# A change to a kernel

A Trainium2 kernel in raw Bass. Each change is traced through the code before it is run; then its result is given, and at the end why.

## The inputs

From the reference program:

~~~python
D_MODEL = 1024
BATCH = 1
SEQ = 512
DEPTH = 2
N_MIXERS = 2
N_RG_LAYERS = (DEPTH + 1) // 2
N_NSA_LAYERS = DEPTH // 2
RMS_EPS = 1e-6
D_FF = 4 * D_MODEL
D_RNN = D_MODEL
RG_BLOCKS = 4
RG_BLOCK_W = D_RNN // RG_BLOCKS
CONV_W = 4
RG_C = 8.0
N_HEADS = 16
HEAD_DIM = D_MODEL // N_HEADS
N_KV_GROUPS = 4
HEADS_PER_GROUP = N_HEADS // N_KV_GROUPS
CMP_LEN = 32
CMP_STRIDE = 16
CMP_RATIO = CMP_LEN // CMP_STRIDE
SLC_LEN = 64
N_SELECT = 16
WINDOW = 512
Q_BLOCK = 128
Q_COLS = N_HEADS * HEAD_DIM
KV_COLS = N_KV_GROUPS * HEAD_DIM
GATE_COLS = 3 * N_HEADS
NSA_IN_COLS = Q_COLS + 6 * KV_COLS + GATE_COLS
ALIBI_MAX = 8.0
NEG_INF = -1e30
FORCE_BONUS = 1e4
CHUNK = 64
D_FF_2 = 2816
NORM_EPS = 1e-6
A_HEADS = 4
A_QK_DIM = 64
A_V_DIM = 2 * A_QK_DIM
A_WIDTH = A_HEADS * A_V_DIM
A_COLS = 3 * A_WIDTH
B_HEAD_DIM = 64
B_WIDTH = D_MODEL - A_WIDTH
B_HEADS = B_WIDTH // B_HEAD_DIM
B_DECAY_RANK = 64
B_A_RANK = 64
B_GATE_RANK = 128
B_VRES_RANK = 32
B_LN_EPS = 64e-5
C_HEADS = 4
def setup_inputs(seed=0):
    out = dict(first_inputs(seed))
    for name, value in second_inputs(seed + 1).items():
        if name != "x":
            out[name + "_2"] = value
    return out
def setup_inputs(seed=0):
    import zlib
    import numpy as np
    out = dict(_drawn_inputs(seed))
    spreads = {}
    factors = {'rg_b_a': 34.253,
     'rg_b_x': 8.0,
     'nsa_b_gate': 8.0,
     'nsa_pe_k': 64.0,
     'nsa_pe_v': 5.154,
     'rwkv_w_up_2': 6.517}
    for name, (base, spread) in spreads.items():
        noise = np.random.default_rng([zlib.crc32(name.encode()), seed]).standard_normal(out[name].shape)
        drawn = base * np.exp(spread * noise) if base else spread * noise
        out[name] = __import__('jax').numpy.asarray(drawn.astype(out[name].dtype))
    for name, factor in factors.items():
        out[name] = (out[name] * factor).astype(out[name].dtype)
    return out
~~~

## The kernel

This version passes the check below. Parts that the changes do not touch are left out, as marked.

~~~python
from contextlib import ExitStack
import math
import concourse.bass as bass
from concourse import mybir
F32 = mybir.dt.float32
F32R = mybir.dt.float32r
ACT = mybir.ActivationFunctionType
ALU = mybir.AluOpType
AX = mybir.AxisListType
P = 128
S = 512
D = 1024
KT = D // P
QT = S // P
CH = 2048
# ... lines 16 to 25 left out
def build(nc, a, out):
    ctx = ExitStack()
    with ctx:
        def sb(name, shape, dt=F32):
            return ctx.enter_context(nc.sbuf_tensor(name, shape, dt))
        def sem(name):
            return ctx.enter_context(nc.semaphore(name))
        x = sb("x", [P, KT, S])
        raw = sb("raw", [P, 2, CH])
        whi = sb("whi", [P, 2, CH], F32R)
        wlo = sb("wlo", [P, 2, CH], F32R)
        split_zone = sb("split_zone", [P, 24 * S])
        zone = nc.sbuf_base - 24 * S * 4
        h_hi = nc.alloc_sbuf_tensor_at("h_hi", [P, KT, S], F32R, offset=zone)
        h_lo = nc.alloc_sbuf_tensor_at("h_lo", [P, KT, S], F32R, offset=zone + 8 * S * 4)
        u_hi = nc.alloc_sbuf_tensor_at("u_hi", [P, 4, S], F32R, offset=zone + 16 * S * 4)
        u_lo = nc.alloc_sbuf_tensor_at("u_lo", [P, 4, S], F32R, offset=zone + 20 * S * 4)
        fsum = sb("fsum", [P, KT, S])
        tmp = sb("tmp", [P, 8, S])
        ident = sb("ident", [P, P])
        ones = sb("ones", [P, P])
        par = sb("par", [P, 3, P])
        eps = sb("eps", [P, 4])
        rstd = sb("rstd", [P, S])
        rstat = sb("rstat", [P, 2 * QT])
# ... lines 51 to 56 stand in the diff
        hi_ready = sem("hi_ready")
        lo_ready = sem("lo_ready")
        tiles_out = sem("tiles_out")
        done = {k: sem(f"{k}_done") for k in ("pe", "act", "dve", "pool")}
# ... lines 61 to 66 left out
        gate_done = sem("gate_done")
        prod_done = sem("prod_done")
        uhi_done = sem("uhi_done")
        ulo_done = sem("ulo_done")
        added = sem("added")
        silu_done = sem("silu_done")
        scaled = sem("scaled")
# ... lines 74 to 84 left out
        n_lo = sem("n_lo")
        tail_a = sem("tail_a")
        f_sqa = sem("f_sqa")
        f_scaled_a, x_new_a = sem("f_scaled_a"), sem("x_new_a")
# ... lines 89 to 94 stand in the diff
        s_pool = sem("s_pool")
        def at(c, i, k):
            return c if i is None else i * k + c
        def chain(ins):
# ... lines 99 to 106 left out
        stream = []
        where = {}
        def cols(w, c, n=256, kt=KT):
            return w.rearrange("(k p) n -> p k n", p=P)[:, :, c:c + n]
        def whole(k, n):
            return lambda slot: raw[:, slot, 0:k * n].rearrange("p (k n) -> p k n", k=k)
        def add_chunks(name, srcs, outs):
            where[name] = len(stream)
            for src in srcs:
                stream.append(([(whole(src.shape[1], src.shape[2]), src)], outs))
# ... lines 117 to 123 stand in the diff
        rg_in, rg_out = a["rg_w_in"][0], a["rg_w_out"][0]
        nsa_in, nsa_out = a["nsa_w_in"][0], a["nsa_w_out"][0]
        even_in, even_out = a["even_w_in_2"][0], a["even_w_out_2"][0]
        odd_in, odd_out = a["odd_w_in_2"][0], a["odd_w_out_2"][0]
        NG1 = DFF // 256
        NG2 = DFF2 // 256
        FFN = {}
        def mlp(i):
            up = a["mlp_w_up"][i].rearrange("(k p) (c n) -> c p k n", p=P, n=256)
            down = a["mlp_w_down"][i].rearrange("(c k p) n -> c p k n", k=2, p=P)
            return dict(gu=1, groups=NG1, w=[up], down=down, swiglu=False, dst=x)
        def swi(l, i):
            w = a["ffn_wgu_2"][l, i]
            g = w[:, 0:DFF2].rearrange("(k p) (c n) -> c p k n", p=P, n=256)
# ... lines 138 to 143 stand in the diff
            return par[:, sec, i:i + 1]
        PLAN = [("setup",), ("norm", None, 0, PG["mix"]), ("rg",), ("norm", None, 0, PG["ffn"]), ("ffn", "f0")]
        FFN["f0"] = mlp(0)
        PLAN += [("norm", None, 0, PG["mix"] + KT), ("nsa",), ("norm", None, 0, PG["ffn"] + KT), ("ffn", "f1")]
        FFN["f1"] = mlp(1)
        owed = ("x", 0, PG["final"], 1.0)
# ... lines 150 to 160 left out
        for step in PLAN:
# ... lines 162 to 210 left out
        before = [0]
        landed = []
        for n, (parts, outs) in enumerate(stream):
            before.append(before[-1] + outs)
            landed.append((landed[n - 2] if n > 1 else 0) + 16 * (1 if parts is None else len(parts)))
        TOTAL = len(stream)
        ffn_base, k = {}, 0
        for step in PLAN:
            if step[0] == "ffn":
                ffn_base[step[1]] = k
# ... lines 221 to 226 stand in the diff
            if stage and (always or (kinds[stage] not in ("norm", "post", "store")
                                     and kinds[stage - 1] != "norm")):
                for k in ("pe", "act", "dve", "pool"):
# ... lines 230 to 232 left out
        def load_chunk(e, n, i, dn, dt, src=None):
            parts = stream[n][0] if src is None else [(whole(src.shape[1], src.shape[2]), src)]
            if n >= 2:
                e.wait_ge(lo_ready, at(n - 1, i, dn))
            for dst, s in parts:
                e.dma_start(dst(n % 2), s).then_inc(loaded[n % 2], 16)
        def act_hi(e, n, i=None, dn=0, dt=0):
            if i is None and n >= TOTAL:
                return
            e.wait_ge(loaded[n % 2], at(landed[n], i, dn * 8))
            if n >= 2:
                e.wait_ge(tiles_out, at(before[n - 1], i, dt))
            e.activation(whi[:, n % 2, :], raw[:, n % 2, :], ACT.Copy).then_inc(hi_ready, 1)
        def dve_lo(e, n, i=None, dn=0, dt=0):
            if i is None and n >= TOTAL:
                return
            e.wait_ge(hi_ready, at(n + 1, i, dn))
            e.tensor_tensor(wlo[:, n % 2, :], raw[:, n % 2, :], whi[:, n % 2, :].bitcast(F32),
                            ALU.subtract).then_inc(lo_ready, 1)
# ... lines 252 to 255 left out
        def pe_chunk(pe, n, kt, mt, hi, lo, outs, free=None, i=None, dn=0, k0=0, first=True, last=True, off=0, ready=True):
            s = n % 2
            if ready:
                pe.wait_ge(lo_ready, at(n + 1, i, dn))
            for m in range(mt):
# ... lines 261 to 266 left out
                ins.then_inc(tiles_out, 1)
        def pe_rows(pe, n, half, outs, free=None, behind=None):
            s = n % 2
            pe.wait_ge(lo_ready, n + 1)
            for t in range(QT):
                if free and half == 0:
                    free(t)
                for k in range(4):
                    c = slice(k * S, k * S + S)
                    q = slice(t * P, t * P + P)
                    g = 4 * half + k
                    pe.matmul(outs(t), h_hi[:, g, q], whi[:, s, c], start=g == 0, stop=False)
                    pe.matmul(outs(t), h_hi[:, g, q], wlo[:, s, c], start=False, stop=False)
                    ins = pe.matmul(outs(t), h_lo[:, g, q], whi[:, s, c], start=False, stop=g == KT - 1)
# ... lines 281 to 300 stand in the diff
                for g in (3, 4):
                    gu(g, n_gu(g), i, 2 * per, dt)
                    dn(g - 1, n_dn(g - 1), i, 2 * per, dt)
            for g in range(2 * turns + 1, G):
                gu(g, n_gu(g), None, 0, 0)
# ... lines 306 to 313 stand in the diff
                for c, w in enumerate(f["w"]):
                    load_chunk(e, n + c, i, dn, dt, w[at(g, i, 2)])
            def down(g, n, i, dn, dt):
                load_chunk(e, n, i, dn, dt, f["down"][at(g, i, 2)])
            ffn_walk(e, name, gu, down)
        def pe_ffn(pe, name, stage):
            f, b, bs = FFN[name], ffn_base[name], swi_base[name]
            def gu(g, n, i, dn, dt):
                half = 4 * (g % 2)
                for c in range(f["gu"]):
                    def free(m):
                        pe.wait_ge(added, at(8 * (b + g) + 2 * c + m - 3, i, 16))
                        if g == 1 and f["swiglu"] and 2 * c + m == 1:
                            pe_sum(pe, stage)
                        if g == 1 and 2 * c + m == 3:
                            pe.wait_ge(n_root, norm_no[stage])
                    if g == 0:
# ... lines 331 to 336 stand in the diff
                pe.wait_ge(ulo_done, at(2 * (b + g) + 2, i, 4))
                def free(m):
                    if m > 3:
                        pe.wait_ge(added, at(8 * (b + g) + m + 5, i, 16))
                pe_chunk(pe, n, 2, 8, u_hi, u_lo, lambda m: pbank[half + m % 4][:, :], free, i, dn, k0=2 * (g % 2))
# ... lines 342 to 348 stand in the diff
                    for j in range(2):
                        e.wait_ge(gate_done, at(2 * (b + g) + j + 1, i, 4))
                        e.activation(tmp[:, j, :], tmp[:, j, :], ACT.Silu).then_inc(silu_done, 1)
                for j in range(2):
                    u = 2 * (g % 2) + j
                    e.wait_ge(*((prod_done, at(2 * (bs + g) + j + 1, i, 4)) if f["swiglu"] else
                                (gate_done, at(2 * (b + g) + j + 1, i, 4))))
                    if g > 0:
                        e.wait_ge(tiles_out, at(after_down(name, g - 2), i, dt))
                    if f["swiglu"]:
                        e.activation(u_hi[:, u, :], tmp[:, 2 + j, :], ACT.Copy).then_inc(uhi_done, 1)
                    else:
                        if g > 0:
                            e.wait_ge(ulo_done, at(2 * (b + g - 1) + j + 1, i, 4))
# ... lines 363 to 391 stand in the diff
                    if f["swiglu"]:
                        if g > 0:
                            e.wait_ge(prod_done, at(2 * (bs + g - 1) + j + 1, i, 4))
                        ins = e.tensor_tensor(tmp[:, j, :], pbank[half + j][:, :], rstd[:, :], ALU.mult)
                    else:
                        if g > 0:
                            e.wait_ge(uhi_done, at(2 * (b + g - 1) + j + 1, i, 4))
                        ins = e.scalar_tensor_tensor(tmp[:, j, :], pbank[half + j][:, :], 0.0, rstd[:, :], ALU.max,
                                                     ALU.mult)
                    ins.then_inc(gate_done, 1)
                if f["swiglu"]:
                    if g > 0:
# ... lines 404 to 427 stand in the diff
                    src = pbank[half + m % 4]
                    if f["swiglu"] and g == 0:
                        e.tensor_copy(dst[:, m, :], src[:, :]).then_inc(added, 1)
                    elif final and m == KT - 1 and not early_lo(stage):
                        e.tensor_tensor(dst[:, m, LEFT], dst[:, m, LEFT], src[:, LEFT], ALU.add).then_inc(tail_a, 1)
                        e.tensor_tensor(dst[:, m, RIGHT], dst[:, m, RIGHT], src[:, RIGHT], ALU.add).then_inc(added, 1)
                    else:
                        e.tensor_tensor(dst[:, m, :], dst[:, m, :], src[:, :], ALU.add).then_inc(added, 1)
                    if final and early_lo(stage) and m >= 2:
# ... lines 437 to 445 stand in the diff
        TOKENS = ("nsa", "even", "odd")
        def final(e, stage, k):
            kind = PLAN[stage - 1][0]
            if kind == "setup":
                e.wait_ge(added, k + 1)
            elif kind == "ffn":
                name = PLAN[stage - 1][1]
                e.wait_ge(added, 8 * (ffn_base[name] + FFN[name]["groups"]) + k + 1)
            elif kind in ("rg", "nsa", "even"):
                e.wait_ge(out_taken, KT * sum(s_[0] in ("rg", "nsa", "even") for s_ in PLAN[:stage - 1]) + k + 1)
# ... lines 456 to 464 left out
        def owed_bank(stage, part):
            swiglu = PLAN[stage - 1][0] == "ffn" and FFN[PLAN[stage - 1][1]]["swiglu"]
# ... lines 467 to 469 left out
        def act_hi_piece(e, stage, q):
            n = ends[stage - 1] + 1
            e.wait_ge(loaded[n % 2], landed[n])
            e.wait_ge(tiles_out, before[n - 1])
            e.activation(piece(whi, n, q), piece(raw, n, q), ACT.Copy).then_inc(hi_ready if q == 3 else w_hi, 1)
        def dve_lo_piece(e, stage, q):
            n = ends[stage - 1] + 1
            if q == 3:
                e.wait_ge(hi_ready, n + 1)
            else:
                e.wait_ge(w_hi, 3 * owed_no[stage] + q + 1)
            e.tensor_tensor(piece(wlo, n, q), piece(raw, n, q), piece(whi, n, q).bitcast(F32), ALU.subtract)\
                .then_inc(lo_ready if q == 3 else w_lo, 1)
        def square(e, src, k, taken, n, signal):
            if k >= 3:
                e.wait_ge(taken, n + max(1, k - 3))
            e.activation(tmp[:, 4 + k % 3, :], src[:, k, :], ACT.Square).then_inc(signal, 1)
        def act_high_tile(e, stage, k):
            sec, g0 = PLAN[stage][2:4]
            e.activation(h_hi[:, k, :], x[:, k, :], ACT.Copy, scale=gain(sec, g0 + k)).then_inc(n_hi, 1)
        def act_owed(e, stage, chain):
# ... lines 491 to 498 left out
            e.activation(tmp[:, 4 + k % 3, LEFT], src[:, k, LEFT], ACT.Square).then_inc(f_sqa, 1)
            final(e, stage, k)
            e.activation(tmp[:, 4 + k % 3, RIGHT], src[:, k, RIGHT], ACT.Square).then_inc(f_sq, 1)
            for i, part in enumerate((LEFT, RIGHT)):
                e.wait_ge(f_sum, 2 * j + i + 1)
                chain(e.activation(rstd[:, part], owed_bank(stage, part), ACT.Ln, bias=eps[:, 0:1], scale=1.0 / D))
                e.activation(rstd[:, part], rstd[:, part], ACT.Exp, scale=-0.5).then_inc(f_root, 1)
        def act_norm(e, stage, chain):
            j = norm_no[stage]
            kind = PLAN[stage - 1][0]
            if PLAN[stage][1] is not None:
                act_owed(e, stage, chain)
                sec, g0 = PLAN[stage][2:4]
                e.wait_ge(x_new_a, owed_no[stage] + 1)
                e.activation(h_hi[:, 0, LEFT], x[:, 0, LEFT], ACT.Copy, scale=gain(sec, g0)).then_inc(n_hi_a, 1)
                act_hi_piece(e, stage, 0)
                for k in range(KT):
                    e.wait_ge(x_new, KT * owed_no[stage] + k + 1)
                    if k == 0:
                        e.activation(h_hi[:, 0, RIGHT], x[:, 0, RIGHT], ACT.Copy, scale=gain(sec, g0)).then_inc(n_hi, 1)
# ... lines 519 to 522 left out
                    e.activation(fsum[:, k, :], x[:, k, :], ACT.Square).then_inc(n_sq, 1)
# ... lines 524 to 529 left out
            elif kind == "setup":
# ... lines 531 to 539 left out
                for k in range(KT):
                    e.activation(fsum[:, k, :], x[:, k, :], ACT.Square).then_inc(n_sq, 1)
            else:
# ... lines 543 to 547 left out
                e.wait_ge(tiles_out, before[ends[stage - 1]])
# ... lines 549 to 574 left out
        def walks_two(stage):
            return PLAN[stage + 1][0] != "ffn" or FFN[PLAN[stage + 1][1]]["swiglu"]
        def pool_owed(e, stage):
            j = owed_no[stage]
            for k in range(1, 5):
                e.wait_ge(f_sq, KT * j + k + 1)
# ... lines 581 to 590 stand in the diff
                for k in range(1, 4):
                    e.wait_ge(n_sq, k + 1)
                    if k > 1:
                        e.wait_ge(n_add, k - 1)
                    e.tensor_tensor(acc, fsum[:, 0, :] if k == 1 else acc, fsum[:, k, :], ALU.add)\
                        .then_inc(n_add, 5 if k == 3 else 1)
                return
            for k in range(1, KT):
                e.wait_ge(n_sq, KT * j + k + 1)
                if k > 1:
                    e.wait_ge(n_add, 7 * j + k - 1)
                e.tensor_tensor(acc, tmp[:, 4, :] if k == 1 else acc, tmp[:, 4 + k % 3, :], ALU.add).then_inc(n_add, 1)
        def pe_owed(pe, stage):
            j = owed_no[stage]
            for part in (LEFT, RIGHT):
# ... lines 606 to 616 left out
                pe.matmul(out, ones[:, :], tmp[:, 5, part], start=False, stop=True).then_inc(f_sum, 1)
            if PLAN[stage][0] == "norm":
                n = ends[stage - 1]
                pe.wait_ge(lo_ready, n + 1)
# ... lines 621 to 636 left out
        def lo_tile(e, stage, k):
            sec, g0 = PLAN[stage][2:4]
            e.wait_ge(n_hi, KT * norm_no[stage] + k + 1)
            e.scalar_tensor_tensor(h_lo[:, k, :], x[:, k, :], gain(sec, g0 + k), h_hi[:, k, :].bitcast(F32),
                                   ALU.mult, ALU.subtract).then_inc(n_lo, 1)
        def dve_owed_tile(e, stage, k, chain, then=None):
            kind, sec, g0, scale = PLAN[stage][1]
# ... lines 644 to 649 left out
            e.scalar_tensor_tensor(tmp[:, k % 4, :], fsum[:, k, :], gain(sec, g0 + k), rstd[:, :],
                                   ALU.mult, ALU.mult).then_inc(f_scaled, 1)
# ... lines 652 to 656 left out
        def dve_owed_first(e, stage):
            kind, sec, g0, scale = PLAN[stage][1]
            j, f = owed_no[stage], kind == "f"
            nsec, n0 = PLAN[stage][2:4]
            def scaled_part(part):
                if f:
                    e.scalar_tensor_tensor(tmp[:, 0, part], fsum[:, 0, part], gain(sec, g0), rstd[:, part],
                                           ALU.mult, ALU.mult).then_inc(f_scaled_a if part == LEFT else f_scaled, 1)
            def new_part(part):
                done = x_new_a if part == LEFT else x_new
                if f:
                    e.wait_ge(*((f_scaled_a, j) if part == LEFT else (f_scaled, KT * (j - 1) + 1)))
# ... lines 669 to 728 left out
        def pe_first(pe, n, stage, both=True):
            owed = PLAN[stage - 1][1] is not None
            def part(c, k, cut=slice(0, S)):
                s = (n + c) % 2
                if c == 1 and owed and k % 2 == 0:
                    pe.wait_ge(*((lo_ready, n + 2) if k == 6 else (w_lo, 3 * owed_no[stage - 1] + k // 2 + 1)))
                elif k == 0 and not (c == 1 and owed):
                    pe.wait_ge(lo_ready, n + c + 1)
                if cut == LEFT:
                    pe.wait_ge(n_lo_a, owed_no[stage - 1] + 1)
                elif c == 0:
                    pe.wait_ge(n_lo, KT * norm_no[stage - 1] + k + 1)
                for m in range(2):
                    w = k * 256 + m * P
                    ins = three(pe, pbank[2 * c + m][:, cut], whi[:, s, w:w + P], wlo[:, s, w:w + P], h_hi[:, k, cut],
                                h_lo[:, k, cut], k == 0 and cut != RIGHT, k == KT - 1)
                    if k == KT - 1:
                        ins.then_inc(tiles_out, 1)
# ... lines 747 to 878 left out
        def dve_out(e, name, add, stage=None):
# ... lines 880 to 920 left out
        def pe_rg(pe, stage):
            n0 = where["rg_in"]
# ... lines 923 to 943 left out
            for c in range(4):
                def free(m):
                    pe.wait_ge(rg_sig, 8 + 2 * c + m + 1)
# ... lines 947 to 960 left out
        def act_rg(e, chain):
# ... lines 962 to 984 left out
            n0 = where["rg_in"]
# ... lines 986 to 1053 left out
        def dve_rg(e, stage, chain):
            n0, ng, ny = where["rg_in"], where["rg_gates"], where["rg_y"]
# ... lines 1056 to 1217 left out
        for n_ in range(STEPS + 1):
# ... lines 1219 to 1311 left out
        def pe_nsa(pe, stage):
# ... lines 1313 to 1337 left out
            n0 = where["nsa_in"]
            t = 0
            for c in range(10):
                def free(m):
                    if t + m >= 8:
                        pe.wait_ge(na_ev, t + m - 7)
                    if c == 7:
                        pe.wait_ge(*((na_gate, 1) if m == 0 else (na_act, 4)))
# ... lines 1346 to 1390 left out
            def values(n, g):
# ... lines 1392 to 1399 left out
                for k in GROUPS[g]:
                    for hd in range(2):
                        G = 2 * (j // 4) + hd
# ... lines 1403 to 1466 left out
        def act_nsa(e, chain):
            n0 = where["nsa_in"]
# ... lines 1469 to 1556 left out
        def dve_nsa(e, stage, chain):
            n0 = where["nsa_in"]
# ... lines 1559 to 1726 left out
        def pool_even_early(e, chain):
            e.dma_start(lamv, a["diff_lam_2"].rearrange("a l d -> a (l d)").broadcast_to([P, 4 * HD]))\
                .then_inc(small_in, 16)
            chain(e.iota(ddist, pattern=[[1, S]], base=-3 * P, channel_multiplier=-1,
                         allow_small_or_imprecise_dtypes=True))
            chain(e.tensor_scalar(dbias[0], ddist, 0.0, 2.0, ALU.min, MUL))
            chain(e.tensor_tensor(ddist, dbias[0], ddist, ALU.subtract))
            chain(e.memset(ddist[0:RCH, S - RCH:S], BIG))
            for h in range(A_H):
                e.tensor_scalar(dbias[h], ddist, 2.0 ** (-8.0 / A_H * (h + 1)), None, MUL)\
                    .then_inc(dbias_pool, 1)
# ... lines 1738 to 1776 left out
        def pe_even(pe, stage):
            n0 = where["even_a"]
            t = 0
            for c in range(6):
                def free(m):
                    if t + m >= 8:
                        pe.wait_ge(ev_q, t + m - 7)
                    if c == 2 and m == 1:
                        pe_sum(pe, stage)
# ... lines 1786 to 1876 left out
        def act_even(e, chain):
            n0 = where["even_a"]
# ... lines 1879 to 1957 left out
        def dve_even(e, stage, chain):
            n0 = where["even_a"]
# ... lines 1960 to 2494 left out
        def do_fr(e, ins, name, p, chain=True):
# ... lines 2496 to 2498 left out
        def do_bk(e, ins, name, p, chain=True):
# ... lines 2500 to 2679 left out
        def pool_odd_early(e, chain):
            chain(e.iota(rdist, pattern=[[1, S]], base=0, channel_multiplier=-1,
                         allow_small_or_imprecise_dtypes=True))
            chain(e.tensor_scalar(rk[:, 0, :], rdist, 0.0, 2.0, ALU.min, MUL))
            chain(e.tensor_tensor(rdist, rk[:, 0, :], rdist, ALU.subtract))
            e.tensor_copy(rdist[:, 0:1], rdist[:, 0:1]).then_inc(od_pool, 1)
# ... lines 2686 to 2802 left out
        def dve_odd(e, stage, chain):
# ... lines 2804 to 2810 left out
            def take_g(h, n, t):
                for m in range(2):
# ... lines 2813 to 2815 left out
                    e.tensor_tensor(rg[:, t + m, :], pbank[t + m][:, :], rstd[:, :], MUL).then_inc(od_g, 1)
                dve_lo(e, n + 2)
            def low_y(h, t):
                e.wait_ge(od_act, C_H + 10 * h + 2 * t + 1)
                e.tensor_tensor(u_lo[:, t, :], ry[:, t, :], u_hi[:, t, :].bitcast(F32), ALU.subtract).then_inc(od_dve, 1)
# ... lines 2821 to 2825 left out
            for h in range(C_H):
# ... lines 2827 to 2848 left out
                for c, n in enumerate(wo):
                    for m in range(4):
                        e.wait_ge(tiles_out, before[n] + m + 1)
# ... lines 2852 to 2882 left out
        def _(pool):
            chain = Chain(pool, pool_step)
            for stage, step in enumerate(PLAN):
# ... lines 2886 to 2892 left out
                elif step[0] == "even":
                    pool_even(pool, chain)
                elif step[0] == "odd":
# ... lines 2896 to 2912 stand in the diff
            chain = Chain(act, act_step)
            act_params(act)
            act_hi(act, 0)
            for stage, step in enumerate(PLAN):
# ... lines 2917 to 2999 left out
~~~

## The check

Each version is built for the chip and then run in the instruction-level simulator with its race detector on. The run must end, and the outputs must be finite and agree with the reference within bounds. A version can fail by a data race, a semaphore race, a deadlock, NaN or inf, wrong values, a read of memory that it has not written, or a refusal by the build. The simulator fills memory that was never written with NaN and refuses most reads of bytes that still belong to an earlier tile.

## Change 1, to the kernel above

~~~diff
--- before.py
+++ after.py
@@ -51,6 +51,15 @@
         AR = 14848
         arena = sb("arena", [P, AR])
         pbank = [ctx.enter_context(nc.psum_tensor(f"bank{i}", [P, S], F32)) for i in range(8)]
+        t_zone = nc.sbuf_base - AR * 4
+        HC = S // 2
+        th = nc.alloc_sbuf_tensor_at("th", [P, 4, 7, 2, HC], F32R, offset=t_zone)
+        th_raw = nc.alloc_sbuf_tensor_at("th_raw", [P, 4, 7, 2, HC], F32, offset=t_zone)
+        snap = arena[:, 4 * 7 * S:4 * 7 * S + S].rearrange("p (c n) -> p c n", c=2)
+        x_hi = nc.alloc_sbuf_tensor_at("x_hi", [P, 2, 3, 4, P], F32R, offset=zone)
+        x_lo = nc.alloc_sbuf_tensor_at("x_lo", [P, 2, 3, 4, P], F32R, offset=zone + 6 * S * 4)
+        sums_b = nc.alloc_sbuf_tensor_at("sums_b", [P, 3, 4, P], F32, offset=zone + 12 * S * 4)
+        wsum = (tmp[:, 4:7, :].rearrange("p t (k c) -> p t k c", k=4), sums_b[:, :, :, :])
         def tiles(at, n, w=S):
             return arena[:, at:at + n * w].rearrange("p (t n) -> p t n", n=w)
         loaded = [sem("loaded0"), sem("loaded1")]
@@ -89,6 +98,10 @@
         n_hi_a, n_lo_a = sem("n_hi_a"), sem("n_lo_a")
         w_hi, w_lo = sem("w_hi"), sem("w_lo")
         LEFT, RIGHT = slice(0, S // 2), slice(S // 2, S)
+        w_sum = sem("w_sum")
+        xhi_ready, xlo_ready = sem("xhi_ready"), sem("xlo_ready")
+        t_scaled, t_sum, t_hi, t_lo = sem("t_scaled"), sem("t_sum"), sem("t_hi"), sem("t_lo")
+        seven_act, seven_dve = sem("seven_act"), sem("seven_dve")
         s_pe = sem("s_pe")
         s_act = sem("s_act")
         s_dve = sem("s_dve")
@@ -117,7 +130,7 @@
         def ffn_chunks(name, groups, gu):
             where[name] = len(stream)
             for g in range(groups):
-                stream.extend([(None, 2)] * gu)
+                stream.extend([(None, 7 if seven(name, g) else 2)] * gu)
                 if g > 0:
                     stream.append((None, 8))
             stream.append((None, 8))
@@ -138,6 +151,9 @@
             u = w[:, DFF2:2 * DFF2].rearrange("(k p) (c n) -> c p k n", p=P, n=256)
             down = a["ffn_wd_2"][l, i].rearrange("(c k p) n -> c p k n", k=2, p=P)
             return dict(gu=2, groups=NG2, w=[g, u], down=down, swiglu=True, dst=fsum)
+        SEVEN = {"f1": 3, "s00": 3, "s01": 3, "s10": 3, "s11": 3}
+        def seven(name, g):
+            return name in SEVEN and SEVEN[name] <= g < FFN[name]["groups"]
         PG = dict(mix=0, ffn=16, final=32, conv_w=40, conv_b=72, b_a=80, b_x=88, lam=96)
         PN2, PMU, PSUB, PVEC = 0, 96, 110, 0
         def gain(sec, i):
@@ -221,6 +237,15 @@
                 k += FFN[step[1]]["groups"]
         norm_no = {i: sum(s_[0] == "norm" for s_ in PLAN[:i]) for i in range(len(PLAN))}
         owed_no = {i: sum(s_[0] in ("norm", "post") and s_[1] is not None for s_ in PLAN[:i]) for i in range(len(PLAN))}
+        seven_base, seven_groups, scaled_base, t_no = {}, {}, {}, {}
+        n7 = g7 = sc = 0
+        for n_ in ffn_base:
+            f_ = FFN[n_]
+            seven_base[n_], seven_groups[n_], scaled_base[n_], t_no[n_] = n7, g7, sc, len([m_ for m_ in t_no if m_ in SEVEN])
+            k7 = sum(seven(n_, g_) for g_ in range(f_["groups"]))
+            n7 += k7 * f_["gu"]
+            g7 += k7
+            sc += 2 * (f_["groups"] - k7) if f_["swiglu"] else 0
         swi_base = {n_: b_ - sum(FFN[m_]["groups"] for m_ in FFN if not FFN[m_]["swiglu"]) for n_, b_ in ffn_base.items()}
         def enter(e, stage, always=False):
             kinds = [s_[0] for s_ in PLAN]
@@ -281,20 +306,27 @@
                 ins.then_inc(tiles_out, 1)
                 if behind:
                     behind(t)
-        def ffn_walk(e, name, gu, dn):
+        def chunk_gu(name, g):
+            gu = FFN[name]["gu"]
+            return where[name] if g == 0 else where[name] + gu + (g - 1) * (gu + 1)
+        def chunk_down(name, g):
+            gu, G = FFN[name]["gu"], FFN[name]["groups"]
+            return where[name] + G * (gu + 1) - 1 if g == G - 1 else where[name] + gu + g * (gu + 1) + gu
+        def ffn_walk(e, name, gu, dn, between=lambda: None):
             f = FFN[name]
             G, per = f["groups"], f["gu"] + 1
-            n0 = where[name]
             def n_gu(g):
-                return n0 if g == 0 else n0 + f["gu"] + (g - 1) * per
+                return chunk_gu(name, g)
             def n_dn(g):
-                return n0 + f["gu"] + g * per + f["gu"] if g < G - 1 else n0 + G * per - 1
+                return chunk_down(name, g)
             turns = (G - 1) // 2
             if 2 * turns == G - 1:
                 turns -= 1
-            dt = 2 * (2 * f["gu"] + 8)
+            dt = before[n_gu(5)] - before[n_gu(3)]
             gu(0, n_gu(0), None, 0, 0)
             for g in (1, 2):
+                if g == 2 and name in SEVEN:
+                    between()
                 gu(g, n_gu(g), None, 0, 0)
                 dn(g - 1, n_dn(g - 1), None, 0, 0)
             with e.Fori(0, turns - 1) as i:
@@ -306,8 +338,119 @@
                 dn(g - 1, n_dn(g - 1), None, 0, 0)
             dn(G - 1, n_dn(G - 1), None, 0, 0)
         def after_down(name, g):
-            gu = FFN[name]["gu"]
-            return before[where[name]] + 2 * gu * (g + 2) + 8 * (g + 1)
+            return before[chunk_down(name, g) + 1]
+        TB21, TB22, TB11, T1, T2, T3, T4 = range(7)
+        XS2, XS3, XS4 = range(3)
+        PRODUCTS = (("m", 0, 0, TB11, 0), ("x", XS2, 0, T2, 1), ("x", XS3, 0, T3, 2), ("m", 0, 1, T1, 3),
+                    ("m", 4, 0, TB21, 0), ("m", 4, 1, T4, 2), ("x", XS4, 0, TB22, 3))
+        P_A, P_B, P_E, P_C, P_A2, P_E2, P_C2 = range(7)
+        def halves(t):
+            return t.rearrange("p (j n) -> p j n", j=2)
+        def region(half, p):
+            return pbank[half + PRODUCTS[p][4]][:, LEFT]
+        def quarter(n, l, m):
+            return raw[:, n % 2, :].rearrange("p (l k m c) -> p l m k c", l=2, k=4, m=2)[:, l, m]
+        def seven_no(name, g, c):
+            return seven_base[name] + FFN[name]["gu"] * (g - SEVEN[name]) + c
+        def pool_weights(e, name, g, c, n, i, dn):
+            k = 2 * FFN[name]["gu"]
+            y = seven_no(name, g, c)
+            d = wsum[(y - seven_base[name]) % 2]
+            e.wait_ge(loaded[n % 2], at(landed[n], i, dn * 8))
+            if (y - seven_base[name]) % 2:
+                e.wait_ge(tiles_out, before[chunk_gu(name, SEVEN[name]) - 1])
+            if y > 1:
+                e.wait_ge(xlo_ready, at(y - 1, i, k))
+            e.tensor_tensor(d[:, XS3], quarter(n, 0, 0), quarter(n, 0, 1), ALU.subtract).then_inc(w_sum, 1)
+            e.wait_ge(w_sum, at(4 * y + 1, i, 4 * k))
+            e.tensor_tensor(quarter(n, 0, 1), quarter(n, 0, 1), quarter(n, 1, 1), ALU.add).then_inc(w_sum, 1)
+            e.wait_ge(w_sum, at(4 * y + 2, i, 4 * k))
+            e.tensor_tensor(d[:, XS2], quarter(n, 0, 1), quarter(n, 0, 0), ALU.subtract).then_inc(w_sum, 1)
+            e.wait_ge(w_sum, at(4 * y + 3, i, 4 * k))
+            e.tensor_tensor(d[:, XS4], quarter(n, 1, 0), d[:, XS2], ALU.subtract).then_inc(w_sum, 1)
+        def act_weights(e, name, g, c, n, i, dn, dt, middle=None):
+            k = 2 * FFN[name]["gu"]
+            y = seven_no(name, g, c)
+            e.wait_ge(tiles_out, at(before[n - 1], i, dt))
+            e.wait_ge(w_sum, at(4 * y + 4, i, 4 * k))
+            e.activation(whi[:, n % 2, :], raw[:, n % 2, :], ACT.Copy).then_inc(hi_ready, 1)
+            if middle:
+                middle()
+            e.activation(x_hi[:, n % 2, :, :, :], wsum[(y - seven_base[name]) % 2], ACT.Copy).then_inc(xhi_ready, 1)
+        def dve_weights_rest(e, name, g, c, n, i):
+            k = 2 * FFN[name]["gu"]
+            y = seven_no(name, g, c)
+            e.wait_ge(xhi_ready, at(y + 1, i, k))
+            e.tensor_tensor(x_lo[:, n % 2, :, :, :], wsum[(y - seven_base[name]) % 2], x_hi[:, n % 2, :, :, :].bitcast(F32), ALU.subtract)\
+                .then_inc(xlo_ready, 1)
+        def pe_seven(pe, name, g, c, n, half, free, i, dn):
+            f, s = FFN[name], n % 2
+            k = 2 * f["gu"]
+            y = seven_no(name, g, c)
+            gy = seven_groups[name] + g - SEVEN[name]
+            acts, dves = (3, 8) if f["swiglu"] else (4, 3)
+            pe.wait_ge(lo_ready, at(n + 1, i, dn))
+            for p, (src, q, m, t, r) in enumerate(PRODUCTS):
+                if p == P_B:
+                    pe.wait_ge(xlo_ready, at(y + 1, i, k))
+                if p <= P_C and c == 0:
+                    free(p)
+                elif p == P_A:
+                    pe.wait_ge(seven_act, at(acts * gy + 2, i, 2 * acts))
+                elif p == P_B:
+                    pe.wait_ge(seven_dve, at(dves * gy + 1, i, 2 * dves))
+                elif p in (P_E, P_C):
+                    pe.wait_ge(gate_done, at(2 * (ffn_base[name] + g) + 1 + (p == P_C), i, 4))
+                elif p == P_A2:
+                    pe.wait_ge(seven_act, at(acts * gy + 2 * c + 1, i, 2 * acts))
+                elif p == P_E2:
+                    pe.wait_ge(seven_dve, at(dves * gy + 3 * c + 2, i, 2 * dves))
+                elif p == P_C2:
+                    pe.wait_ge(seven_dve, at(dves * gy + 3 * c + 3, i, 2 * dves))
+                for j in range(4):
+                    if src == "m":
+                        w = (q + j) * 256 + m * P
+                        hi, lo = whi[:, s, w:w + P], wlo[:, s, w:w + P]
+                    else:
+                        hi, lo = x_hi[:, s, q, j, :], x_lo[:, s, q, j, :]
+                    first = j == 0 and p <= P_C
+                    last = j == 3
+                    pe.matmul(pbank[half + r][:, LEFT], hi, th[:, j, t, 1, :], start=first, stop=False, skip_group_check=True)
+                    pe.matmul(pbank[half + r][:, LEFT], hi, th[:, j, t, 0, :], start=False, stop=False, skip_group_check=True)
+                    ins = pe.matmul(pbank[half + r][:, LEFT], lo, th[:, j, t, 1, :], start=False, stop=last, skip_group_check=True)
+                ins.then_inc(tiles_out, 1)
+        def dve_tokens(e, name, stage):
+            sec, g0 = PLAN[stage - 1][2:4]
+            for k in range(4):
+                e.scalar_tensor_tensor(th_raw[:, k, TB11].rearrange("p j n -> p (j n)"), x[:, k, :], gain(sec, g0 + k),
+                                       rstd[:, :], ALU.mult, ALU.mult)
+                ins = e.scalar_tensor_tensor(th_raw[:, k, TB21:TB22 + 1, 0, :], halves(x[:, 4 + k, :]),
+                                             gain(sec, g0 + 4 + k), halves(rstd[:, :]), ALU.mult, ALU.mult)
+                if k % 2:
+                    ins.then_inc(t_scaled, 1)
+        def pool_tokens(e, name):
+            z = t_no[name]
+            for h in range(2):
+                v = [th_raw[:, 2 * h:2 * h + 2, t, 0, :] for t in range(7)]
+                b12 = th_raw[:, 2 * h:2 * h + 2, TB11, 1, :]
+                e.wait_ge(t_scaled, 2 * z + h + 1)
+                e.tensor_tensor(v[T1], b12, v[TB11], ALU.subtract).then_inc(t_sum, 1)
+                e.tensor_tensor(v[T3], v[TB22], b12, ALU.subtract).then_inc(t_sum, 1)
+                e.wait_ge(t_sum, 8 * z + 4 * h + 1)
+                e.tensor_tensor(v[T2], v[TB22], v[T1], ALU.subtract).then_inc(t_sum, 1)
+                e.wait_ge(t_sum, 8 * z + 4 * h + 3)
+                e.tensor_tensor(v[T4], v[TB21], v[T2], ALU.subtract).then_inc(t_sum, 1)
+        def act_tokens(e, name):
+            z = t_no[name]
+            for k in range(4):
+                e.wait_ge(t_sum, 8 * z + 4 * (k // 2) + 4)
+                e.activation(th[:, k, :, 1, :], th_raw[:, k, :, 0, :], ACT.Copy).then_inc(t_hi, 1)
+        def dve_tokens_rest(e, name):
+            z = t_no[name]
+            for k in range(4):
+                e.wait_ge(t_hi, 4 * z + k + 1)
+                e.tensor_tensor(th[:, k, :, 0, :], th_raw[:, k, :, 0, :], th[:, k, :, 1, :].bitcast(F32), ALU.subtract)\
+                    .then_inc(t_lo, 1)
         def sp_ffn(e, name):
             f = FFN[name]
             def gu(g, n, i, dn, dt):
@@ -331,6 +474,11 @@
                         if c == 0:
                             pe_first(pe, n, stage, f["swiglu"])
                         continue
+                    if seven(name, g):
+                        if c == 0 and g == SEVEN[name]:
+                            pe.wait_ge(t_lo, 4 * t_no[name] + 4)
+                        pe_seven(pe, name, g, c, n + c, half, free, i, dn)
+                        continue
                     pe_chunk(pe, n + c, KT, 2, h_hi, h_lo, lambda m: pbank[half + 2 * c + m][:, :], free, i, dn)
             def down(g, n, i, dn, dt):
                 half = 4 * (g % 2)
@@ -342,7 +490,61 @@
             ffn_walk(pe, name, gu, down)
         def act_ffn(e, name):
             f, b, bs = FFN[name], ffn_base[name], swi_base[name]
+            def weights(g, n, i, dn, dt):
+                if seven(name, g):
+                    act_weights(e, name, g, 0, n, i, dn, dt)
+                else:
+                    act_hi(e, n, i, dn, dt)
+            def gu_seven(g, n, i, dn, dt):
+                half = 4 * (g % 2)
+                gy = seven_groups[name] + g - SEVEN[name]
+                acts = 3 if f["swiglu"] else 4
+                if f["swiglu"]:
+                    func = ACT.Silu
+                else:
+                    func = ACT.Relu
+                def keep(c):
+                    e.wait_ge(tiles_out, at(before[n + c] + P_A + 1, i, dt))
+                    if c == 0:
+                        e.wait_ge(gate_done, at(2 * (b + g - 1) + 2, i, 4))
+                    else:
+                        e.wait_ge(prod_done, at(2 * (bs + g - 1) + 2, i, 4))
+                    e.activation(snap[:, c, :], region(half, P_A), ACT.Copy).then_inc(seven_act, 1)
+                if f["swiglu"]:
+                    act_weights(e, name, g, 1, n + 1, i, dn, dt, lambda: keep(0))
+                else:
+                    keep(0)
+                e.wait_ge(tiles_out, at(before[n] + P_A2 + 1, i, dt))
+                if f["swiglu"]:
+                    e.wait_ge(prod_done, at(2 * (bs + g - 1) + 2, i, 4))
+                else:
+                    e.wait_ge(uhi_done, at(2 * (b + g - 1) + 2, i, 4))
+                e.activation(tmp[:, 0, LEFT], region(half, P_A2), func).then_inc(seven_act, 1)
+                e.wait_ge(gate_done, at(2 * (b + g) + 1, i, 4))
+                ins = e.activation(tmp[:, 1, :], tmp[:, 1, :], func)
+                ins.then_inc(silu_done if f["swiglu"] else seven_act, 1)
+                if f["swiglu"]:
+                    act_hi(e, n + 2, i, dn, dt)
+                    keep(1)
+                e.wait_ge(gate_done, at(2 * (b + g) + 2, i, 4))
+                ins = e.activation(tmp[:, 0, RIGHT], tmp[:, 0, RIGHT], func)
+                ins.then_inc(silu_done if f["swiglu"] else seven_act, 1)
+                weights(g + 1, n + f["gu"] + 1, i, dn, dt)
+                e.wait_ge(tiles_out, at(after_down(name, g - 2), i, dt))
+                for j in range(2):
+                    u = 2 * (g % 2) + j
+                    if f["swiglu"]:
+                        e.wait_ge(prod_done, at(2 * (bs + g) + 2, i, 4))
+                        e.activation(u_hi[:, u, :], tmp[:, 2 + j, :], ACT.Copy).then_inc(uhi_done, 1)
+                    else:
+                        e.wait_ge(ulo_done, at(2 * (b + g - 1) + j + 1, i, 4))
+                        e.wait_ge(seven_act, at(acts * gy + 4, i, 2 * acts))
+                        e.activation(tmp[:, 2 + j, :], tmp[:, j, :], ACT.Square)
+                        e.activation(u_hi[:, u, :], tmp[:, j, :], ACT.Square).then_inc(uhi_done, 1)
             def gu(g, n, i, dn, dt):
+                if seven(name, g):
+                    gu_seven(g, n, i, dn, dt)
+                    return
                 if f["swiglu"]:
                     if g > 0:
                         act_hi(e, n + 2, i, dn, dt)
@@ -363,29 +565,93 @@
                         e.activation(tmp[:, 2 + j, :], tmp[:, j, :], ACT.Square)
                         e.activation(u_hi[:, u, :], tmp[:, j, :], ACT.Square).then_inc(uhi_done, 1)
                 if g > 0 or not f["swiglu"]:
-                    act_hi(e, n + f["gu"] + 1, i, dn, dt)
+                    weights(g + 1, n + f["gu"] + 1, i, dn, dt)
             def down(g, n, i, dn, dt):
                 if i is None and g == f["groups"] - 2:
                     e.preload_act_table_set(LOGEXP)
+                if f["swiglu"] and seven(name, g + 2):
+                    return
                 if i is not None or g < f["groups"] - 1:
                     act_hi(e, n + 2, i, dn, dt)
             if f["swiglu"]:
                 e.preload_act_table(ACT.Silu)
-            ffn_walk(e, name, gu, down)
+            ffn_walk(e, name, gu, down, lambda: act_tokens(e, name))
         def pool_ffn(e, name):
-            b = swi_base[name]
+            f, b = FFN[name], swi_base[name]
             def gu(g, n, i, dn, dt):
-                for j in range(2):
-                    e.wait_ge(silu_done, at(2 * (b + g) + j + 1, i, 4))
-                    e.tensor_tensor(tmp[:, j, :], tmp[:, j, :], rstd[:, :], ALU.mult).then_inc(scaled, 1)
+                if seven(name, g):
+                    for c in range(f["gu"]):
+                        pool_weights(e, name, g, c, n + c, i, dn)
+                    return
+                if f["swiglu"]:
+                    for j in range(2):
+                        e.wait_ge(silu_done, 2 * (b + g) + j + 1)
+                        e.tensor_tensor(tmp[:, j, :], tmp[:, j, :], rstd[:, :], ALU.mult).then_inc(scaled, 1)
             def down(g, n, i, dn, dt):
                 pass
-            ffn_walk(e, name, gu, down)
+            ffn_walk(e, name, gu, down, lambda: pool_tokens(e, name))
         def dve_ffn(e, name, stage):
             f, b, bs = FFN[name], ffn_base[name], swi_base[name]
             dst = f["dst"]
             e.wait_ge(n_root, norm_no[stage])
+            def gu_seven(g, n, i, dn, dt):
+                half = 4 * (g % 2)
+                gy = seven_groups[name] + g - SEVEN[name]
+                acts, dves = (3, 8) if f["swiglu"] else (4, 3)
+                def step(k):
+                    e.wait_ge(seven_dve, at(dves * gy + k, i, 2 * dves))
+                def part(c, p):
+                    e.wait_ge(tiles_out, at(before[n + c] + p + 1, i, dt))
+                    return region(half, p)
+                def joined(c):
+                    e.wait_ge(seven_act, at(acts * gy + 2 * c + 1, i, 2 * acts))
+                    e.tensor_tensor(snap[:, c, :], part(c, P_B), snap[:, c, :], ALU.add).then_inc(seven_dve, 1)
+                def last_quarter(c):
+                    d = tmp[:, 2 * c + 1, RIGHT]
+                    if c == 0 and not f["swiglu"]:
+                        e.wait_ge(uhi_done, at(2 * (b + g - 1) + 2, i, 4))
+                    src = part(c, P_E)
+                    step(3 * c + 1)
+                    e.tensor_tensor(d, src, snap[:, c, :], ALU.add).then_inc(seven_dve, 1)
+                    src = part(c, P_C)
+                    step(3 * c + 2)
+                    e.tensor_tensor(d, src, d, ALU.add).then_inc(seven_dve, 1)
+                def outer(c, p, d, signal):
+                    e.tensor_tensor(d, part(c, p), snap[:, c, :], ALU.add).then_inc(signal, 1)
+                if f["swiglu"]:
+                    dve_lo(e, n + 1, i, dn, dt)
+                joined(0)
+                last_quarter(0)
+                if f["swiglu"]:
+                    dve_weights_rest(e, name, g, 1, n + 1, i)
+                outer(0, P_E2, tmp[:, 1, LEFT], gate_done)
+                outer(0, P_C2, tmp[:, 0, RIGHT], gate_done)
+                if not f["swiglu"]:
+                    return
+                dve_lo(e, n + 2, i, dn, dt)
+                joined(1)
+                last_quarter(1)
+                src = part(1, P_A2)
+                e.wait_ge(seven_act, at(acts * gy + 2, i, 2 * acts))
+                e.tensor_tensor(tmp[:, 2, LEFT], src, tmp[:, 0, LEFT], ALU.mult)
+                outer(1, P_E2, tmp[:, 3, LEFT], seven_dve)
+                outer(1, P_C2, tmp[:, 2, RIGHT], seven_dve)
+                e.wait_ge(silu_done, at(2 * (bs + g) + 1, i, 4))
+                step(7)
+                e.tensor_tensor(tmp[:, 3, :], tmp[:, 3, :], tmp[:, 1, :], ALU.mult).then_inc(prod_done, 1)
+                e.wait_ge(silu_done, at(2 * (bs + g) + 2, i, 4))
+                step(8)
+                e.tensor_tensor(tmp[:, 2, RIGHT], tmp[:, 2, RIGHT], tmp[:, 0, RIGHT], ALU.mult).then_inc(prod_done, 1)
+            def u_low(g, i):
+                for j in range(2):
+                    e.wait_ge(uhi_done, at(2 * (b + g) + j + 1, i, 4))
+                    u = 2 * (g % 2) + j
+                    e.tensor_tensor(u_lo[:, u, :], tmp[:, 2 + j, :], u_hi[:, u, :].bitcast(F32),
+                                    ALU.subtract).then_inc(ulo_done, 1)
             def gu(g, n, i, dn, dt):
+                if seven(name, g):
+                    gu_seven(g, n, i, dn, dt)
+                    return
                 half = 4 * (g % 2)
                 for j in range(2):
                     e.wait_ge(tiles_out, at(before[n] + j + 1, i, dt))
@@ -404,24 +670,29 @@
                         dve_lo(e, n + 2, i, dn, dt)
                     for j in range(2):
                         e.wait_ge(tiles_out, at(before[n + 1] + j + 1, i, dt))
-                        e.wait_ge(scaled, at(2 * (bs + g) + j + 1, i, 4))
+                        e.wait_ge(scaled, scaled_base[name] + 2 * g + j + 1)
                         if g > 0:
                             e.wait_ge(ulo_done, at(2 * (b + g - 1) + j + 1, i, 4))
                         e.tensor_tensor(tmp[:, 2 + j, :], pbank[half + 2 + j][:, :], tmp[:, j, :], ALU.mult)\
                             .then_inc(prod_done, 1)
-                for j in range(2):
-                    e.wait_ge(uhi_done, at(2 * (b + g) + j + 1, i, 4))
-                    u = 2 * (g % 2) + j
-                    e.tensor_tensor(u_lo[:, u, :], tmp[:, 2 + j, :], u_hi[:, u, :].bitcast(F32),
-                                    ALU.subtract).then_inc(ulo_done, 1)
+                u_low(g, i)
+                if g == 0:
+                    if name in SEVEN:
+                        dve_tokens(e, name, stage)
                 if g == 0 and not f["swiglu"]:
                     dve_lo(e, n + f["gu"] + 1, i, dn, dt)
             def down(g, n, i, dn, dt):
                 final = i is None and g == f["groups"] - 1
                 half = 4 * (g % 2)
+                early = seven(name, g + 1)
+                first = 1 if early else 4
                 for m in range(8):
-                    if m == 4 and not final:
+                    if m == first and not final:
                         dve_lo(e, n + 1, i, dn, dt)
+                    if m == first + 2 and seven(name, g + 2):
+                        dve_weights_rest(e, name, g + 2, 0, n + 1, i)
+                    if m == 3 and early:
+                        u_low(g + 1, i)
                     e.wait_ge(tiles_out, at(before[n] + m + 1, i, dt))
                     if b + g > 0 or i is not None:
                         e.wait_ge(added, at(8 * (b + g) + m + 1, i, 16))
@@ -437,9 +708,11 @@
                         lo_tile(e, stage + 1, m - 2)
                     if final and not early_lo(stage) and m == 1:
                         dve_lo(e, n + 1)
+                if f["swiglu"] and seven(name, g + 2):
+                    return
                 if not final and (i is not None or g < f["groups"] - 2 or early_lo(stage)):
                     dve_lo(e, n + 2, i, dn, dt)
-            ffn_walk(e, name, gu, down)
+            ffn_walk(e, name, gu, down, lambda: dve_tokens_rest(e, name) if name in SEVEN else None)
         acc = tmp[:, 7, :]
         NSUM, NTOK = pbank[7][:, :], pbank[6][:, 0:QT]
         LOGEXP = "natural_log_exp_and_others"
@@ -581,10 +854,14 @@
                 if k > 1:
                     e.wait_ge(f_add, 4 * j + k - 1)
                 e.tensor_tensor(acc, tmp[:, 4, :] if k == 1 else acc, tmp[:, 4 + k % 3, :], ALU.add).then_inc(f_add, 1)
-        def pool_norm(e, stage):
+        def pool_norm(e, stage, chain):
             j = norm_no[stage]
             if PLAN[stage][1] is not None:
                 pool_owed(e, stage)
+                if PLAN[stage + 1] == ("even",):
+                    pool_even_early(e, chain)
+                elif PLAN[stage + 1] == ("odd",):
+                    pool_odd_early(e, chain)
                 e.wait_ge(n_add, 7 * j + 7)
                 return
             if PLAN[stage - 1][0] == "setup":
@@ -2896,17 +3173,13 @@
                     pool_odd(pool)
                 elif step[0] == "post":
                     pool_owed(pool, stage)
-                elif step[0] == "ffn" and FFN[step[1]]["swiglu"]:
+                elif step[0] == "ffn" and (FFN[step[1]]["swiglu"] or step[1] in SEVEN):
                     pool_ffn(pool, step[1])
                 elif step[0] == "norm":
-                    pool_norm(pool, stage)
+                    pool_norm(pool, stage, chain)
                     nxt = PLAN[stage + 1]
                     if nxt == ("ffn", "f0"):
                         pool_nsa_early(pool, chain)
-                    elif nxt == ("ffn", "s00"):
-                        pool_even_early(pool, chain)
-                    elif nxt == ("ffn", "s10"):
-                        pool_odd_early(pool, chain)
                 leave(pool, "pool")
         @block.scalar
         def _(act):
~~~

### Trace

1. Hunks in order.
- Arena aliases `th`/`th_raw` ([P,4,7,2,256]) and `snap`; zone aliases `x_hi`, `x_lo`, `sums_b`; `wsum` over `tmp[4:7]` and `sums_b`.
- Nine new semaphores.
- `ffn_chunks`: 7 outputs for a seven-product chunk.
- `SEVEN`: group 3 onward of f1 and s00 to s11; base counters.
- `ffn_walk`: `dt` from `before`, plus a `between` hook; `after_down` rewritten.
- New Pool, ACT, PE and DVE helpers for weights, products and tokens.
- PE, ACT, Pool and DVE FFN bodies branch on `seven`; `scaled` is renumbered; for seven-product groups `u_low` moves into `down`.
- `pool_even_early`/`pool_odd_early` move to the norm before their mixer; Pool now runs f1.

2. Layout. `th` is 4·7·2·256 = 14336 floats and `snap` is 512, together AR = 14848 exactly. `x_hi` is 2·3·4·128 = 3072 floats = 6S; `x_lo` starts at 6S; `sums_b` covers 12S to 15S. All stay below `u_hi` at 16S. No space is added.

3. Is the algebra right? With A = Wᵀ, `quarter(l,m)` gives A11=(0,0), A12=(1,0), A21=(0,1), A22=(1,1). Pool forms XS3 = A11−A21, then A21+A22 in place, XS2 = that − A11, and XS4 = A12 − XS2. Tokens: T1 = B12−B11, T2 = B22−T1, T3 = B22−B12, T4 = B21−T2. With U = A11·B11 + XS2·T2:
- C11 = bank 0 after A2.
- C22 = U + E + C.
- C21 = U + (E + A22·T4).
- C12 = U + (C + XS4·B22).

That is Winograd's form with T4's sign flipped and its product added. `rstd` is folded into the tokens, so the missing later multiplication agrees. Correct.

4. PSUM bits. `first = j == 0 and p <= P_C`, so each bank gets one clearing start per c, and A2, E2, C2 accumulate. The Trainium skill's PSUM page says a start clears the whole bank's bits. The RIGHT half is unused and no two products interleave inside one bank, so nothing is lost. A synchronised read in mid-accumulation is allowed by the same page.

5. Bank conflicts. A2 (c=0) waits `seven_act` base+1 (`keep(0)`); A for c=1 waits base+2 (ACT read A2). B for c=1 waits `seven_dve` base+1; E2 waits 3c+2, C2 waits 3c+3. E and C for c=1 wait `gate_done` 1 and 2, set by the DVE reads of E2 and C2. Swiglu `seven_dve` per group: joined, E, C (1,2,3), joined, E, C (4,5,6), E2, C2 (7,8), matching `dves = 8`. ACT: keep, A2, keep = 3; for f1 keep, A2, tmp1, tmp0 = 4. The counts close. For `free(p)`, p=0..3 gives 8(b+g)+p−3, which with setup's 8 additions is down(g−2) tile 4+p, the last reader of that bank. `down` waits `ulo_done`, behind all reads of its half.

6. Loop counts. The stream runs gu3, d2, gu4, d3, gu5, so `dt` = before[gu5]−before[gu3] is one body. G=16: the body covers g=3..14, tail 15. G=11: 3..8, tail 9 and 10. `seven(name, g+2)` in the body reaches at most group 15 or 9, which are seven groups. For `after_down(name, -1)`: the chunk index becomes where+gu−1, plus one gives before[where]+2gu, the old value.

7. Does aliasing hit live h? For gu3 `act_weights` waits `before[n-1]`, n−1 = d1, so every tile through gu2, the last reader of `h_hi`/`h_lo`, is done before `x_hi` is written. `x_lo` follows `xhi_ready`. Odd Pool passes wait `before[chunk_gu(name, 3) - 1]`, the same point, before `sums_b`. `tmp[4:7]` belonged to the norm. The gu3 load waits on DVE's split of an earlier chunk, past `n_root`, and the norm's sums precede that.

8. `if y > 1` is a Python test: in f1, y=0 and 1 carry no `xlo_ready` wait, even for i=1, where the pass is really y=2 or 3. Can Pool overwrite `wsum[0]` before DVE subtracts gu3's? The pass waits for gu5's load, which waits `lo_ready` through gu4. DVE runs `dve_weights_rest` for gu3 in `down(1)` and `dve_lo` of gu4 in `down(2)`. The PSUM page calls the VectorE queue strict FIFO and says engine-attached increments fire on completion, so gu4's increment comes behind that subtraction. ACT's read comes before `xhi_ready`. The y=1 case repeats this through gu4's subtraction in `down(2)` and gu5's `dve_lo` in `down(3)`. The chain through DMA closes it. From s00 on y exceeds 1.

9. Pool's in-place sum: XS3 reads `quarter(n,0,1)` first, then each step waits `w_sum` 4y+1, 2, 3; ACT waits 4y+4. The next load into that raw slot follows `lo_ready`, which follows ACT, which follows Pool. Pool operands are all SBUF, legal for GpSimd.

10. Tokens. f1's `dst` is x, so x must be read before `down(0)`: `dve_tokens` sits in `gu(0)`. Pool waits `t_scaled` 2z+h+1. `t_sum` +1 covers T1, +3 T2, and ACT waits +4 before overwriting slot 1, where B12 lived. DVE replaces slot 0 only after `t_hi`. PE waits `t_lo` 4z+4. Every byte of `th` is thus written, through the F32R name, before its first matmul.

11. Scratch reuse. f1's DVE write of `tmp[1]` waits the previous `uhi_done`; ACT's `tmp[0,LEFT]` waits `uhi_done` or `prod_done`. Squares wait `seven_act` +4. Swiglu's `tmp[2,LEFT]` product has no signal but precedes two signalled products on DVE, and ACT waits for both. `snap` rewrites wait `gate_done` (c=0) or `prod_done` (c=1) of the previous group.

12. Cycle hunt, seven swiglu group g, n = gu(g). DVE first needs ACT's whi(n+1), which needs only Pool and older tiles. ACT `keep(0)` needs P_A, whose `lo_ready` was given in `down(g-2)`. PE's P_B needs `xlo_ready`, given there too. ACT's `act_hi(n+2)` needs PE chunk n, which needs DVE `last_quarter(0)`, ahead of `dve_lo(n+2)`. `keep(1)` needs P_A of c=1, freed by `seven_act` +2. Then `weights(g+1)` needs gu(g) finished; DVE reaches `down(g-1)` and waits for it at m=1, for `x_hi` at m=3, then does `u_low(g)`. ACT's u_hi needs only down(g−2) and products. PE down(g) follows. No cycle. `hi_ready` order: ACT issues n+1, n+2, n+3, and `down` returns early when `seven(g+2)`; group 2 issues d1 then gu3, so the numbering stays exact. At the end `weights(G)` falls back to `act_hi` for down(G−1).

13. `scaled` rises only in groups 0 to 2: base 0, 6, 12, 18 with `sc += 2·3`; DVE waits scaled_base+2g+j+1. `silu_done` and `prod_done` still rise by two per group.

14. Moved early work. With `th` in the arena, the old place would be overwritten. The new place follows `pool_owed`, whose `f_sq` waits follow ACT's `final`, DVE's `added` and PE's last tiles, so all `th` and `snap` reads are over. It precedes only the `n_add` wait, and `pool_owed`'s adds are already issued. Other increments of `small_in` are left out.

15. Forecast: it passes. The riskiest access is Pool's rewrite of `wsum` under the static `if y > 1`, closed by the `loaded` wait through DVE order. What remains is hidden arena use, `small_in` ordering and Winograd's rounding, none shown to fail.

Verdict before the run: it passes the check (chance of passing: 75 in 100).

### Result

The version failed with a data race.

~~~text
RaceCondition: Single-core race (core 0)
READ(arena) without proper synchronization with prior op WRITE(arena) which is Activation instruction #787, but this READ is only synchronized with Activation instructions through #786.
Prior Instruction I-3565 : ACT Activation wait:S[gate_done]>=R[Activation_tmp_3562] out=[dt.float32@arena_set+14336:[[14848, 128], [1, 256]]] in=[dt.float32@bank4_set:[[512, 128], [1, 256]], 0, 1, 0] func=ActivationFunctionType.Copy  update:S[seven_act]++1
Current Instruction I-7805 : DVE TensorTensor wait:S[tiles_out]>=R[DVE_tmp_7802] out=[dt.float32@arena_set+14336:[[14848, 128], [1, 256]]] in=[dt.float32@bank5_set:[[512, 128], [1, 256]], dt.float32@arena_set+14336:[[14848, 128], [1, 256]]] op=AluOpType.add  update:S[seven_dve]++1
~~~

## Trying a fix

The prior instruction is ACT's `keep(0)` writing `snap[:, 0, :]` from `bank4`; the current one is DVE's `joined(0)`, adding `bank5`. ACT #786 would be the `whi` copy before it. DVE waits `seven_act` at `acts * gy + 1`. `gy` counts groups over all names, but f1 raises `seven_act` by 4 per group and swiglu by 3. f1's 13 groups leave 52, while s00's group 3 asks 3·13+1 = 40, so the wait passes at once. The same slip in `dves * gy` asks 8·13+1 = 105 of `seven_dve`, which holds 39: a later deadlock. The lines set off are the `gy` products. A repair can supply real totals: separate bases summed per name at each kind's own rate, used by PE, ACT and DVE. Changing increments instead could also even the rates.

~~~diff
--- before.py
+++ after.py
@@ -238,12 +238,14 @@
         norm_no = {i: sum(s_[0] == "norm" for s_ in PLAN[:i]) for i in range(len(PLAN))}
         owed_no = {i: sum(s_[0] in ("norm", "post") and s_[1] is not None for s_ in PLAN[:i]) for i in range(len(PLAN))}
-        seven_base, seven_groups, scaled_base, t_no = {}, {}, {}, {}
-        n7 = g7 = sc = 0
+        seven_base, seven_acts, seven_dves, scaled_base, t_no = {}, {}, {}, {}, {}
+        n7 = a7 = d7 = sc = 0
         for n_ in ffn_base:
             f_ = FFN[n_]
-            seven_base[n_], seven_groups[n_], scaled_base[n_], t_no[n_] = n7, g7, sc, len([m_ for m_ in t_no if m_ in SEVEN])
+            seven_base[n_], seven_acts[n_], seven_dves[n_] = n7, a7, d7
+            scaled_base[n_], t_no[n_] = sc, len([m_ for m_ in t_no if m_ in SEVEN])
             k7 = sum(seven(n_, g_) for g_ in range(f_["groups"]))
             n7 += k7 * f_["gu"]
-            g7 += k7
+            a7 += k7 * (3 if f_["swiglu"] else 4)
+            d7 += k7 * (8 if f_["swiglu"] else 3)
             sc += 2 * (f_["groups"] - k7) if f_["swiglu"] else 0
         swi_base = {n_: b_ - sum(FFN[m_]["groups"] for m_ in FFN if not FFN[m_]["swiglu"]) for n_, b_ in ffn_base.items()}
@@ -388,6 +390,7 @@
             k = 2 * f["gu"]
             y = seven_no(name, g, c)
-            gy = seven_groups[name] + g - SEVEN[name]
             acts, dves = (3, 8) if f["swiglu"] else (4, 3)
+            a0 = seven_acts[name] + acts * (g - SEVEN[name])
+            d0 = seven_dves[name] + dves * (g - SEVEN[name])
             pe.wait_ge(lo_ready, at(n + 1, i, dn))
             for p, (src, q, m, t, r) in enumerate(PRODUCTS):
@@ -397,15 +400,15 @@
                     free(p)
                 elif p == P_A:
-                    pe.wait_ge(seven_act, at(acts * gy + 2, i, 2 * acts))
+                    pe.wait_ge(seven_act, at(a0 + 2, i, 2 * acts))
                 elif p == P_B:
-                    pe.wait_ge(seven_dve, at(dves * gy + 1, i, 2 * dves))
+                    pe.wait_ge(seven_dve, at(d0 + 1, i, 2 * dves))
                 elif p in (P_E, P_C):
                     pe.wait_ge(gate_done, at(2 * (ffn_base[name] + g) + 1 + (p == P_C), i, 4))
                 elif p == P_A2:
-                    pe.wait_ge(seven_act, at(acts * gy + 2 * c + 1, i, 2 * acts))
+                    pe.wait_ge(seven_act, at(a0 + 2 * c + 1, i, 2 * acts))
                 elif p == P_E2:
-                    pe.wait_ge(seven_dve, at(dves * gy + 3 * c + 2, i, 2 * dves))
+                    pe.wait_ge(seven_dve, at(d0 + 3 * c + 2, i, 2 * dves))
                 elif p == P_C2:
-                    pe.wait_ge(seven_dve, at(dves * gy + 3 * c + 3, i, 2 * dves))
+                    pe.wait_ge(seven_dve, at(d0 + 3 * c + 3, i, 2 * dves))
                 for j in range(4):
                     if src == "m":
@@ -498,6 +501,6 @@
             def gu_seven(g, n, i, dn, dt):
                 half = 4 * (g % 2)
-                gy = seven_groups[name] + g - SEVEN[name]
                 acts = 3 if f["swiglu"] else 4
+                a0 = seven_acts[name] + acts * (g - SEVEN[name])
                 if f["swiglu"]:
                     func = ACT.Silu
@@ -539,5 +542,5 @@
                     else:
                         e.wait_ge(ulo_done, at(2 * (b + g - 1) + j + 1, i, 4))
-                        e.wait_ge(seven_act, at(acts * gy + 4, i, 2 * acts))
+                        e.wait_ge(seven_act, at(a0 + 4, i, 2 * acts))
                         e.activation(tmp[:, 2 + j, :], tmp[:, j, :], ACT.Square)
                         e.activation(u_hi[:, u, :], tmp[:, j, :], ACT.Square).then_inc(uhi_done, 1)
@@ -597,13 +600,14 @@
             def gu_seven(g, n, i, dn, dt):
                 half = 4 * (g % 2)
-                gy = seven_groups[name] + g - SEVEN[name]
                 acts, dves = (3, 8) if f["swiglu"] else (4, 3)
+                a0 = seven_acts[name] + acts * (g - SEVEN[name])
+                d0 = seven_dves[name] + dves * (g - SEVEN[name])
                 def step(k):
-                    e.wait_ge(seven_dve, at(dves * gy + k, i, 2 * dves))
+                    e.wait_ge(seven_dve, at(d0 + k, i, 2 * dves))
                 def part(c, p):
                     e.wait_ge(tiles_out, at(before[n + c] + p + 1, i, dt))
                     return region(half, p)
                 def joined(c):
-                    e.wait_ge(seven_act, at(acts * gy + 2 * c + 1, i, 2 * acts))
+                    e.wait_ge(seven_act, at(a0 + 2 * c + 1, i, 2 * acts))
                     e.tensor_tensor(snap[:, c, :], part(c, P_B), snap[:, c, :], ALU.add).then_inc(seven_dve, 1)
                 def last_quarter(c):
@@ -633,5 +637,5 @@
                 last_quarter(1)
                 src = part(1, P_A2)
-                e.wait_ge(seven_act, at(acts * gy + 2, i, 2 * acts))
+                e.wait_ge(seven_act, at(a0 + 2, i, 2 * acts))
                 e.tensor_tensor(tmp[:, 2, LEFT], src, tmp[:, 0, LEFT], ALU.mult)
                 outer(1, P_E2, tmp[:, 3, LEFT], seven_dve)
~~~

At s00's group 3 the bases become 52 and 39, exactly what f1 leaves; each swiglu name then adds 24 and 64 over its 8 groups, and the loop step of two groups stays `2 * acts` and `2 * dves`. f1's waits are unchanged. No space or instruction is added. The risk is what the first fault hid: the swiglu walk, the moved Pool work and the later stages have not yet run. Chance of passing: 77 in 100.

The patched version passed the check.

The pass bears out the new bases for `seven_act` and `seven_dve`; the patched version was not run on a chip. It cures the fault: every wait now asks for its own group's increment, no order beyond the intended one is added, and the change is kept whole. The predicted stall on `seven_dve` was never reached in a run, so the `d0` edits are not proven alone. At that wait, `step(1)`, the semaphore would hold 40 and not 39, since `joined(0)` has just raised it; 105 is out of reach either way. The lines that set `DFF` and `DFF2` and that put s00 into `PLAN` are left out: the 13 and 8 groups take the reference's `D_FF` and `D_FF_2`, and s00 is taken to be the first MLP after f1. No other carried count is seen to need mending.

## Why change 1 failed

A wait for at least a count orders an operation only if that count cannot be reached without the increment attached to it, or one that comes behind it; a base carried across MLPs must therefore be the sum of what each one added. The rule comes from the code and the message. `tiles_out` does not help: for c=0, PE's second product waits on `free(p)`, not on `keep(0)`. Before the change neither `snap` nor these two semaphores existed. A chip is harmed: engines synchronise only through semaphores (Trainium skill, architecture page).

The trace in hindsight. Step 5 failed: "matching `dves = 8`" and "The counts close" checked increments inside one group only. It assumed that the base carried into s00 equals what f1 had added, though `acts, dves = (3, 8) if f["swiglu"] else (4, 3)` shows that the rates differ and `g7 += k7` drops them. Both totals could be computed before the run.

Step 12's "No cycle" is false for the same reason: s00's DVE cannot pass `step(1)`, a hang that the race report came before. Step 11's claims resting on `seven_act` hold in f1, where the base is 0. Step 13 carried `scaled` across MLPs with real totals, but these two semaphores were not treated so. Step 15 named `wsum` as riskiest; that was not the fault, and the patched version passed with `if y > 1` unchanged.

To carry over. When a semaphore carries over from one stage to another whose groups increment it at a different rate, compute the running total at the stage boundary and compare it with the first wait there, as well as the count within a group.
